# A change to a kernel

A Trainium2 kernel in raw Bass. Each change is traced through the code before it is run; then its result is given, and at the end why.

## The inputs

From the reference program:

~~~python
D_MODEL = 1024
BATCH = 1
SEQ = 512
DEPTH = 1
CHUNK = 64
Q_BLOCK = 128
POOL_WIDTH = D_MODEL // 2
POOL_WINDOWS = (2, 4, 8, 16)
N_POOL_GROUPS = len(POOL_WINDOWS)
POOL_GROUP = POOL_WIDTH // N_POOL_GROUPS
SB_HEAD_DIM = 64
SB_HEADS = (D_MODEL // 2) // SB_HEAD_DIM
SB_WIDTH = SB_HEADS * SB_HEAD_DIM
IN_WIDTH = POOL_WIDTH + 3 * SB_WIDTH
N_BRANCHES = 2
D_FF = 4 * D_MODEL
RMS_EPS = 1e-6
DEPTH_2 = 2
N_META = 16
N_A_LAYERS = DEPTH_2 // 2
N_B_LAYERS = DEPTH_2 - N_A_LAYERS
NORM_EPS = 1e-6
GDN_QK_HEADS = 8
GDN_V_HEADS = 16
GDN_DK = 128
GDN_DV = 128
GDN_CONV = 4
GDN_CHUNK = 64
GDN_QK_W = GDN_QK_HEADS * GDN_DK
GDN_V_W = GDN_V_HEADS * GDN_DV
GDN_CONV_W = 2 * GDN_QK_W + GDN_V_W
GDN_IN_W = GDN_CONV_W + GDN_V_W + 2 * GDN_V_HEADS
MLA_HEADS = 16
MLA_NOPE = 128
MLA_ROPE = 64
MLA_V = 128
MLA_Q_RANK = 256
MLA_KV_RANK = 128
MLA_QK = MLA_NOPE + MLA_ROPE
MLA_V_W = MLA_HEADS * MLA_V
MLA_IN_W = MLA_Q_RANK + MLA_V_W
ROPE_THETA = 10000.0
def setup_inputs(seed=0):
    out = dict(first_inputs(seed))
    for name, value in second_inputs(seed + 1).items():
        if name != "x":
            out[name + "_2"] = value
    return out
def setup_inputs(seed=0):
    import zlib
    import numpy as np
    out = dict(_drawn_inputs(seed))
    spreads = {}
    factors = {'pool_scale': 3.732,
     'b_gate': 8.0,
     'g_post_mix': 3.021,
     'g_pre_mlp': 3.278,
     'g_post_mlp': 3.426,
     'pre_norm_2': 2.696,
     'post_norm_2': 3.822,
     'gdn_out_norm_2': 5.064,
     'kv_norm_2': 5.725,
     'kv_latent_norm_2': 5.904,
     'mla_q_latent_norm_2': 8.0}
    for name, (base, spread) in spreads.items():
        noise = np.random.default_rng([zlib.crc32(name.encode()), seed]).standard_normal(out[name].shape)
        drawn = base * np.exp(spread * noise) if base else spread * noise
        out[name] = __import__('jax').numpy.asarray(drawn.astype(out[name].dtype))
    for name, factor in factors.items():
        out[name] = (out[name] * factor).astype(out[name].dtype)
    return out
~~~

## The kernel

This version passes the check below. Parts that the changes do not touch are left out, as marked.

~~~python
import concourse.bass as bass
import numpy as np
from concourse import mybir
from contextlib import ExitStack
F32 = mybir.dt.float32
FR = mybir.dt.float32r
BF16 = mybir.dt.bfloat16
ALU = mybir.AluOpType
ACT = mybir.ActivationFunctionType
AX = mybir.AxisListType
P = 128
D = 1024
KT = D // P
SEQ, META = 512, 16
T = META + SEQ
HALF = T // 2
# ... lines 17 to 19 left out
NG = 4
HG = 4
UNITS = tuple((2 * p + a, i) for p in range(2) for a, i in
              ((0, 0), (1, 2), (0, 1), (1, 3), (1, 0), (0, 2), (1, 1), (0, 3)))
CHUNKS = 5
LATER = CHUNKS - 1
# ... lines 26 to 32 left out
P_GDN = P_FF + 64
P_KV = P_GDN + 64
# ... lines 35 to 47 left out
BLK = 16
# ... lines 49 to 75 left out
def two(ap):
    return ap.rearrange("p (a b) -> p a b", a=2)
def build(nc, A, out):
    ctx = ExitStack()
    with ctx:
# ... lines 81 to 84 left out
        with nc.sbuf_tensor("y_late", [P, KT * T], FR) as late:
            YX = late[:].rearrange("p (h k t) -> p h k t", h=2, k=4)
        X = sb("x_res", KT * T)[:].rearrange("p (k t) -> p k t", k=KT)
        x_home = nc.dram_tensor("x_home", (P, KT, T), F32).ap()
# ... lines 89 to 93 left out
        def level_mask(l, n):
            at = mats[0:n, META_LEVELS, BLK * l:BLK * (l + 1)] if n == META else \
# ... lines 96 to 122 left out
        F = sb("work", 9408)
        with nc.sbuf_tensor("y_split", [P, 2 * KT * T], FR) as yt:
            Y = yt[:].rearrange("p (h k t) -> p h k t", h=2, k=KT)
# ... lines 126 to 132 left out
        PS = ctx.enter_context(nc.psum_tensor("ps", [P, 8, 512], F32))
        def acc2(b):
            return PS[:, b:b + 2, 0:HALF]
# ... lines 136 to 141 left out
        NK = norm_scratch(F, 4224, T)
# ... lines 143 to 173 left out
        accT = F[:, 0:KT * T].rearrange("p (k t) -> p k t", k=KT)
# ... lines 175 to 237 left out
        def sem(name):
            if name not in sems:
                sems[name] = ctx.enter_context(nc.semaphore(name))
            return sems[name]
        landed = [sem(f"landed{i}") for i in range(RING)]
        hi_ready = sem("hi_ready")
        lo_ready = sem("lo_ready")
        used = sem("panel_used")
        def mat(i, n=P):
            return mats[0:n, i, 0:n]
        def col(name, i=0, n=P):
            return cols[0:n, COL[name] + i:COL[name] + i + 1]
        def turn(p, i, length):
            return p if i is None else p + i * length
        def split_high(act, p, i=None, length=0):
            s = p % RING
            rounds = 16 * (p // RING + 1)
            act.wait_ge(landed[s], rounds if i is None else rounds + i * (16 * length // RING))
            if p >= RING:
                act.wait_ge(used, turn(p - RING + 1, i, length))
            act.activation(wsp[:, s, 0, :], raw[:, s, :], ACT.Copy).then_inc(hi_ready, 1)
# ... lines 259 to 263 left out
        def mm3(pe, o, wh, wl, xh, xl, start, stop):
            pe.matmul(o, wh, xh, start=start, stop=False)
            pe.matmul(o, wh, xl, start=False, stop=False)
            return pe.matmul(o, wl, xh, start=False, stop=stop)
        def mm3t(pe, b, wh, wl, x, k, start, stop):
            for a in range(2):
                c = slice(a * HALF, (a + 1) * HALF)
                last = mm3(pe, PS[:, b + a, 0:HALF], wh, wl, x[:, 0, k, c], x[:, 1, k, c], start, stop)
            return last
        def panel(p, kt):
            s = p % RING
            c = slice(kt * P, (kt + 1) * P)
            return wsp[:, s, 0, c], wsp[:, s, 1, c]
        def tile_512(pe, p, b, x, i=None, length=0, x_ready=None, signal=True):
# ... lines 278 to 283 left out
            last.then_inc(used, 1)
        def tile_T(pe, p, b, x, i=None, length=0, x_ready=None):
            pe.wait_ge(lo_ready, turn(p + 1, i, length))
            for kt in range(KT):
                if x_ready is not None:
                    pe.wait_ge(*split_ready(x_ready, kt + 1))
                last = mm3t(pe, b, *panel(p, kt), x, kt, kt == 0, kt == KT - 1)
            last.then_inc(used, 1)
        NORMS = ["n1", "nA", "n2", "nB", "n3", "nC", "n4", "nD"]
        SPLITS = ["n1", "n2", "n3", "n4", "n5"]
        SCALED = ["n1", "n3"]
        ADDS = ["nA", "nB", "nC", "nD"]
        ON_PE = ["n3", "n4"]
        ON_DVE = ["n1", "nA", "n2", "nB", "nC", "nD"]
        POOL_ADDS = (3, 5, 7)
        DVE_ADDS = (0, 1, 2, 4, 6)
        COUNTED = {"norm_sq": (NORMS, KT), "norm_ln": (NORMS, 1), "norm_rs": (NORMS, 1), "norm_acc": (ON_PE, KT),
                   "norm_sum": (ON_DVE, KT - 2), "norm_mean": (ON_DVE, 1), "norm_branch": (ADDS, KT),
                   "norm_added": (ADDS, len(DVE_ADDS)), "norm_added_pool": (ADDS, len(POOL_ADDS)),
# ... lines 303 to 309 stand in the diff
        def split_ready(tag, k):
            return sem("norm_lo"), nth("norm_lo", tag, k)
        def added(tag, k):
            if k in POOL_ADDS:
                return sem("norm_added_pool"), nth("norm_added_pool", tag, POOL_ADDS.index(k) + 1)
            return sem("norm_added"), nth("norm_added", tag, DVE_ADDS.index(k) + 1)
        def squares_read(tag, k):
            if tag in ON_PE:
                return sem("norm_acc"), nth("norm_acc", tag, k + 1)
            return sem("norm_sum"), nth("norm_sum", tag, max(1, k))
        def norm_square(act, tag, src, N, kt, ready=None):
            if ready is not None:
                act.wait_ge(*ready(kt))
            if kt >= 2:
                act.wait_ge(*squares_read(tag, kt - 2))
            act.activation(N["sq"][kt % 2], src(kt), ACT.Square).then_inc(sem("norm_sq"), 1)
        def norm_squares(act, tag, src, N, ready=None):
            for kt in range(KT):
                norm_square(act, tag, src, N, kt, ready)
        def norm_sum_step(dve, tag, N, kt):
            dve.wait_ge(sem("norm_sq"), nth("norm_sq", tag, kt + 1))
            if kt > 1:
                dve.wait_ge(*squares_read(tag, kt - 1))
            dve.tensor_tensor(N["sum"], N["sq"][0] if kt == 1 else N["sum"], N["sq"][kt % 2],
                              ALU.add).then_inc(sem("norm_sum"), 1)
        def norm_sum(dve, tag, N):
            for kt in range(1, KT - 1):
                norm_sum_step(dve, tag, N, kt)
        def norm_mean(pe, tag, N, wide, b=4, m=MEAN_D):
            if tag in ON_PE:
                for kt in range(KT):
                    pe.wait_ge(sem("norm_sq"), nth("norm_sq", tag, kt + 1))
                    for a in range(2 if wide else 1):
                        w = HALF if wide else SEQ
                        last = pe.matmul(PS[:, b + a, 0:w], mat(m), N["sq"][kt % 2][:, a * w:(a + 1) * w],
                                         start=kt == 0, stop=kt == KT - 1)
                    last.then_inc(sem("norm_acc"), 1)
                return
            pe.wait_ge(*squares_read(tag, KT - 2))
            parts = ((b, slice(0, HALF)), (b + 1, slice(HALF, T))) if wide else ((b, slice(0, SEQ)),)
            for bank_, r in parts:
                pe.matmul(PS[:, bank_, 0:r.stop - r.start], mat(m), N["sum"][:, r], start=True, stop=False,
                          skip_group_check=True)
            pe.wait_ge(sem("norm_sq"), nth("norm_sq", tag, KT))
            for bank_, r in parts:
                last = pe.matmul(PS[:, bank_, 0:r.stop - r.start], mat(m), N["sq"][(KT - 1) % 2][:, r],
                                 start=False, stop=True, skip_group_check=True)
            last.then_inc(sem("norm_mean"), 1)
        def norm_rsqrt(act, tag, N, wide, b=4, to=None):
            if tag in ON_PE:
                act.wait_ge(*squares_read(tag, KT - 1))
            else:
                act.wait_ge(sem("norm_mean"), nth("norm_mean", tag, 1))
            src = acc2(b) if wide else PS[:, b, :]
            dst = two(N["rs"]) if wide else N["rs"]
            act.activation(dst, src, ACT.Ln, bias=col("eps")).then_inc(sem("norm_ln"), 1)
            act.wait_ge(sem("norm_ln"), nth("norm_ln", tag, 1))
            act.activation(N["rs"] if to is None else to, N["rs"], ACT.Exp, scale=-0.5).then_inc(sem("norm_rs"), 1)
        def norm_apply(dve, tag, src, gain, N, lo_at, need=None):
            dve.wait_ge(sem("norm_rs"), nth("norm_rs", need or tag, 1))
# ... lines 370 to 373 left out
                    dve.scalar_tensor_tensor(out=N["tmp"][kt % 2], in0=src(kt), scalar=col(gain, kt),
                                             in1=N["rs"], op0=ALU.mult, op1=ALU.mult)\
                       .then_inc(sem("norm_scaled"), 1)
                if kt:
                    dve.wait_ge(sem("norm_hi"), nth("norm_hi", tag, kt))
                    dve.tensor_tensor(lo_at(1, kt - 1), N["tmp"][(kt - 1) % 2],
                                      lo_at(0, kt - 1).bitcast(F32), ALU.subtract)\
                       .then_inc(sem("norm_lo"), 1)
# ... lines 382 to 384 left out
                act.activation(at(0, kt), N["tmp"][kt % 2], ACT.Copy).then_inc(sem("norm_hi"), 1)
        def norm_add(dve, tag, src, gain, N, c, rs):
            dve.wait_ge(sem("norm_rs"), nth("norm_rs", tag, 1))
# ... lines 388 to 390 left out
                dve.scalar_tensor_tensor(out=N["tmp"][kt % 2], in0=src(kt), scalar=col(gain, kt),
                                         in1=rs, op0=ALU.mult, op1=ALU.mult)\
                   .then_inc(sem("norm_branch"), 1)
                if kt in DVE_ADDS:
                    dve.wait_ge(sem("norm_branch"), nth("norm_branch", tag, kt + 1))
                    dve.tensor_tensor(X[:, kt, c], X[:, kt, c], N["tmp"][kt % 2], ALU.add)\
                       .then_inc(sem("norm_added"), 1)
            dve.wait_ge(*added(tag, KT - 1))
        def gained_high(act, tag, kt, dst, src, gain, ready=None):
            if ready is not None:
                act.wait_ge(*ready)
            act.activation(dst, src, ACT.Copy, scale=col(gain, kt)).then_inc(sem("norm_hi"), 1)
        def gained_low(dve, tag, kt, dst, src, gain, hi):
            dve.wait_ge(sem("norm_hi"), nth("norm_hi", tag, kt + 1))
            dve.scalar_tensor_tensor(out=dst, in0=src, scalar=col(gain, kt), in1=hi.bitcast(F32),
                                     op0=ALU.mult, op1=ALU.subtract).then_inc(sem("norm_lo"), 1)
        def norm_add_odd(pool, tag, N, c):
            for kt in POOL_ADDS:
                pool.wait_ge(sem("norm_branch"), nth("norm_branch", tag, kt + 1))
                pool.tensor_tensor(X[:, kt, c], X[:, kt, c], N["tmp"][1], ALU.add)\
                    .then_inc(sem("norm_added_pool"), 1)
        REAL, ALL = slice(META, T), slice(0, T)
# ... lines 413 to 437 left out
        def sigmoid(act, count, buf, out_ap):
            act.wait_ge(sem("sig_min"), count)
            act.activation(buf, buf, ACT.Ln, bias=1.0).then_inc(sem("sig_ln"), 1)
            act.wait_ge(sem("sig_ln"), count)
            act.activation(out_ap, buf, ACT.Exp, scale=-1.0).then_inc(sem("sigmoid"), 1)
# ... lines 443 to 445 left out
        def joined(ap, l, odd):
            if len(ap.shape) == 2:
                return ap.rearrange("p (q two b) -> p q two b", two=2, b=2 ** l)[:, :, odd, :]
            return ap.rearrange("p h (q two b) -> p h q two b", two=2, b=2 ** l)[:, :, :, odd, :]
        def gst(i, n, k):
            return i * n + k
        TAIL_HALVES = (slice(0, SEQ // 2), slice(SEQ // 2, SEQ))
# ... lines 453 to 459 stand in the diff
            return sem("norm_sq"), nth("norm_sq", "nD", KT * h + k + 1)
        def tail_sum(h, k):
            return sem("norm_sum"), nth("norm_sum", "nD", (KT - 2) * h + max(1, k))
        def tail_mean(h):
            return sem("norm_mean"), nth("norm_mean", "nD", h + 1)
        def tail_root(name, h):
            return sem(name), nth(name, "nD", h + 1)
        def tail_branch(h, k):
            return sem("norm_branch"), nth("norm_branch", "nD", KT * h + k + 1)
        def tail_done(h, k):
            if k in POOL_ADDS:
                return sem("norm_added_pool"), nth("norm_added_pool", "nD", len(POOL_ADDS) * h + POOL_ADDS.index(k) + 1)
            return sem("norm_added"), nth("norm_added", "nD", len(DVE_ADDS) * h + DVE_ADDS.index(k) + 1)
        MIX_HALVES = (slice(0, SEQ // 2), slice(SEQ // 2, SEQ))
        MIX_WHOLE = 4
        MIX_BANKS = (4, 5, 6, 7, 0, 1, 2, 3)
        def mix_tokens(h):
            return slice(META + MIX_HALVES[h].start, META + MIX_HALVES[h].stop)
# ... lines 478 to 482 left out
            return sem("norm_sq"), nth("norm_sq", "nA", j + 1 if j < MIX_WHOLE else j + 4 * h + 1)
        def mix_sum(h, j):
            return sem("norm_sum"), nth("norm_sum", "nA", j if j < MIX_WHOLE else j + 3 * h)
        def mix_mean(h):
            return sem("norm_mean"), nth("norm_mean", "nA", h + 1)
        def mix_root(name, h):
            return sem(name), nth(name, "nA", h + 1)
        def mix_branch(h, k):
            return sem("norm_branch"), nth("norm_branch", "nA", KT * h + k + 1)
        def mix_added(h, k):
            if k in POOL_ADDS:
                return sem("norm_added_pool"), nth("norm_added_pool", "nA", len(POOL_ADDS) * h + POOL_ADDS.index(k) + 1)
            return sem("norm_added"), nth("norm_added", "nA", len(DVE_ADDS) * h + DVE_ADDS.index(k) + 1)
        def mix_high(h, k):
            return sem("norm_hi"), nth("norm_hi", "n2", KT * h + k + 1)
        def mix_low(h, k):
            return sem("norm_lo"), nth("norm_lo", "n2", KT * h + k + 1)
        def two_passes(g, c):
            return g > 0 and 0 < c < LATER
        def square_high(g, c):
            whole = sum(CHUNKS + sum(two_passes(b, d) for d in range(CHUNKS)) for b in range(g))
            return sem("g_sqo"), whole + sum(1 + two_passes(g, d) for d in range(c + 1))
# ... lines 505 to 510 stand in the diff
        @block.sync
        def _(sp):
            for q in range(4):
                sp.dma_start(X[:, 2 * q:2 * q + 2, META:T], A["x"][:, 2 * q:2 * q + 2, :]).then_inc(x_part(q), 16)
            sp.dma_start(cols[:, :], A["cols"]).then_inc(sem("consts_in"), 16)
            sp.dma_start(mats[:, 0:NEG_TRIL_16, :], A["mats"][:, 0:NEG_TRIL_16, :]).then_inc(sem("consts_in"), 16)
# ... lines 517 to 520 left out
            sp.dma_start(X[:, :, 0:META], A["meta"]).then_inc(sem("late_in"), 16)
# ... lines 522 to 525 left out
            def refill(p, i=None, length=0):
                sp.wait_ge(lo_ready, turn(p + 1, i, length))
# ... lines 528 to 594 left out
        def _(pool):
# ... lines 596 to 604 left out
                    pool.tensor_tensor(X[:, k, c], X[:, k, c], N1["tmp"][1][:, MIX_HALVES[h]], ALU.add)\
                        .then_inc(sem("norm_added_pool"), 1)
# ... lines 607 to 619 left out
            def gdn_group(g, first):
# ... lines 621 to 624 left out
                def eliminate(k):
                    n = BLK - 1 - k
                    tmp = lane_tmp[:, 0:n * k].rearrange("p (i j) -> p i j", j=k)
# ... lines 628 to 666 left out
                    pool.wait_ge(sem("z_lo"), gst(g, 4, 0))
# ... lines 668 to 674 left out
                pool.tensor_tensor(TN[0][0:META, :, 0:META],
                                   mats[0:META, IDENT:IDENT + 1, 0:META].to_broadcast([META, HG, META]),
                                   C0[0][0:META, :, 0:META], ALU.subtract).then_inc(sem("g_t0"), 1)
                for k in range(3, NM):
                    mask(k)
                pool.wait_ge(sem("g_t16"), gst(g, LATER, LATER))
                low(8)
                for c in range(CHUNKS):
                    attend_mask(c)
                for j in range(9, 12 if first else 16):
                    low(j)
# ... lines 686 to 692 stand in the diff
            def mla_group(g, first):
                for j in range(MLA_FIRST if first else 12):
                    p, i, length = mla_panel(j, g)
                    split_low(pool, p + AHEAD, i, length)
            mla_loop(pool, mla_group)
            for p in range(PANELS - 4 + AHEAD, PANELS):
                split_low(pool, p)
            for h, r in enumerate(TAIL_HALVES):
                for k in POOL_ADDS:
                    pool.wait_ge(*tail_branch(h, k))
                    pool.tensor_tensor(X[:, k, real(r)], X[:, k, real(r)], N2r["tmp"][1][:, r], ALU.add)\
                        .then_inc(sem("norm_added_pool"), 1)
        @block.scalar
        def _(act):
            act.preload_act_table_set("natural_log_exp_and_others")
            norm_squares(act, "n1", lambda k: X[:, k, REAL], N1, ready=lambda k: (x_part(k // 2), 16))
            act.wait_ge(sem("consts_in"), 32)
            act.activation(ones_r[:, 0, :], mats[:, NEG_TRI, :], ACT.Copy).then_inc(sem("const_act"), 1)
# ... lines 711 to 820 left out
                act.activation(N1["sq"][j % 2][:, r], mixf[:, j, r], ACT.Square).then_inc(sem("norm_sq"), 1)
# ... lines 822 to 825 left out
                   .then_inc(sem("norm_ln"), 1)
                act.wait_ge(*mix_root("norm_ln", h))
                act.activation(N1["rs"][:, r], N1["rs"][:, r], ACT.Exp, scale=-0.5).then_inc(sem("norm_rs"), 1)
# ... lines 829 to 832 left out
                   .then_inc(sem("norm_hi"), 1)
# ... lines 834 to 923 left out
            def gdn_group(g, first):
# ... lines 925 to 946 left out
                    act.activation(two(l2r[t % 2]), acc2(6), ACT.Ln, bias=col("eps")).then_inc(sem("l2_ln"), 1)
                    act.wait_ge(sem("l2_ln"), c)
                    act.activation(l2r[t % 2], l2r[t % 2], ACT.Exp, scale=-0.5).then_inc(sem("l2_rs"), 1)
                def decays(c):
# ... lines 951 to 955 left out
                    for h in range(HG):
                        act.activation(e[:, h, :], PS[0:n, DECAY_BANK[c], h * P:h * P + n], ACT.Abs,
                                       scale=1.0 if c else -1.0,
                                       bias=smg[0:n, 2, c, h:h + 1]).then_inc(sem("g_eabs"), 1)
# ... lines 960 to 1050 left out
                def norm_o(c):
                    n = tokens(c)[1]
                    at = gst(g, CHUNKS, c + 1)
# ... lines 1054 to 1056 left out
                    act.activation(RO[:, :, 0:n], bank(2, n), ACT.Ln, bias=col("eps"),
                                   scale=-1.0 / P if two_passes(g, c) else 1.0).then_inc(sem("g_oln"), 1)
# ... lines 1059 to 1072 left out
                for c in range(CHUNKS):
                    n = tokens(c)[1]
                    at = gst(g, CHUNKS, c + 1)
# ... lines 1076 to 1090 left out
                    act.wait_ge(sem("g_o"), at)
                    act.activation(SQO[:, :, 0:n], bank(4, n), ACT.Square).then_inc(sem("g_sqo"), 1)
                    if two_passes(g, c):
                        count = square_high(g, c)[1]
                        act.wait_ge(sem("g_sqo"), count - 1)
                        act.wait_ge(sem("g_store"), at - 1)
                        act.activation(sq_hi[:, :, 0:n], SQO[:, :, 0:n], ACT.Copy).then_inc(sem("g_sqo"), 1)
                    if c < 4:
                        sigmoid_z(c)
                norm_o(CHUNKS - 1)
                if first:
                    act.wait_ge(sem("x_moved"), 32)
                else:
                    p, i, length = gdn_panel(15, g)
                    act.wait_ge(used, turn(p + 1, i, length))
# ... lines 1106 to 1133 stand in the diff
            act.activation(NK["sq"][0], rt[1], ACT.Square).then_inc(sem("lat_act"), 1)
            split_high(act, P_KV + 4)
            act.wait_ge(sem("lat_pe"), 1)
            act.activation(two(rt[0]), acc2(0), ACT.Ln, bias=col("eps")).then_inc(sem("lat_act"), 1)
            act.wait_ge(sem("lat_act"), 2)
            act.activation(rt[0], rt[0], ACT.Exp, scale=-0.5).then_inc(sem("lat_act"), 1)
            act.wait_ge(sem("lat_dve"), 6)
            act.activation(qsq[0], qlat[0], ACT.Square).then_inc(sem("lat_act"), 1)
            act.wait_ge(sem("lat_dve"), 7)
            act.activation(ckv[:, 0, :], rt[1], ACT.Copy).then_inc(sem("lat_act"), 1)
            act.activation(gate_rs, NK["rs"][:, META:T], ACT.Copy).then_inc(sem("lat_act"), 1)
            split_high(act, P_KV + 5)
            act.wait_ge(sem("lat_dve"), 9)
            act.activation(qsq[1], qlat[1], ACT.Square).then_inc(sem("lat_act"), 1)
            act.wait_ge(sem("lat_pe"), 2)
            act.activation(qrs, PS[:, 3, :], ACT.Ln, bias=col("eps")).then_inc(sem("lat_act"), 1)
            act.wait_ge(sem("lat_act"), 8)
            act.activation(qrs, qrs, ACT.Exp, scale=-0.5).then_inc(sem("lat_act"), 1)
# ... lines 1152 to 1226 left out
                act.activation(N2r["sq"][k % 2][:, r], accT[:, k, real(r)], ACT.Square).then_inc(sem("norm_sq"), 1)
# ... lines 1228 to 1230 left out
                act.activation(N2r["rs"][:, r], PS[:, 0, r], ACT.Ln, bias=col("eps")).then_inc(sem("norm_ln"), 1)
                act.wait_ge(*tail_root("norm_ln", h))
                act.activation(tail_rs(h), N2r["rs"][:, r], ACT.Exp, scale=-0.5).then_inc(sem("norm_rs"), 1)
# ... lines 1234 to 1241 left out
        def _(dve):
# ... lines 1243 to 1355 left out
                    dve.wait_ge(sem("out_half"), j - MIX_WHOLE + 1)
# ... lines 1357 to 1360 left out
            def sum_mix(h, j):
                r = slice(0, SEQ) if j < MIX_WHOLE else MIX_HALVES[h]
                total = N1["sum"][:, r]
# ... lines 1364 to 1366 left out
                dve.tensor_tensor(total, N1["sq"][0][:, r] if j == 1 else total, N1["sq"][j % 2][:, r], ALU.add)\
                   .then_inc(sem("norm_sum"), 1)
# ... lines 1369 to 1373 left out
                dve.scalar_tensor_tensor(out=N1["tmp"][k % 2][:, r], in0=mixf[:, k, r], scalar=col("g_post_mix", k),
                                         in1=N1["rs"][:, r], op0=ALU.mult, op1=ALU.mult)\
                   .then_inc(sem("norm_branch"), 1)
                if k in DVE_ADDS:
                    dve.wait_ge(*mix_branch(h, k))
                    dve.tensor_tensor(X[:, k, c], X[:, k, c], N1["tmp"][k % 2][:, r], ALU.add)\
                       .then_inc(sem("norm_added"), 1)
# ... lines 1381 to 1385 left out
                   .then_inc(sem("norm_lo"), 1)
# ... lines 1387 to 1420 left out
            dve.wait_ge(sem("norm_rs"), nth("norm_rs", "n2", 1))
# ... lines 1422 to 1428 left out
                    dve.scalar_tensor_tensor(out=relu[b], in0=PS[:, m % 4, :], scalar=0.0, in1=N1["rs"],
                                             op0=ALU.max, op1=ALU.mult).then_inc(sem("ff_relu"), 1)
# ... lines 1431 to 1445 left out
            dve.memset(tiny[:, 8:9], 0.0).then_inc(sem("g_add"), 8)
# ... lines 1447 to 1478 left out
            def gdn_group(g, first):
# ... lines 1480 to 1514 left out
                def gram(b, c):
                    if c == 0:
                        return PS[0:META, b, 0:2 * P].rearrange("p (h n) -> p h n", h=2)[:, :, 0:META]
                    at = 2 * P * ((c - 1) % 2)
# ... lines 1519 to 1678 left out
                       .then_inc(sem("z_lo"), 1)
# ... lines 1680 to 1685 left out
                        dve.wait_ge(sem("out_half"), 4 + gst(g, 4, m // 2 + 1 - 4))
                    dve.wait_ge(sem("g_add"), gst(g, 8, m + 1 - 8))
                    dve.tensor_tensor(two(accT[:, m, :]), two(accT[:, m, :]), acc2(6), ALU.add)\
                       .then_inc(sem("g_add"), 1)
                def square_low(c):
                    n = tokens(c)[1]
                    at = gst(g, CHUNKS, c + 1)
# ... lines 1693 to 1696 left out
                for c in range(CHUNKS):
                    o, n = tokens(c)
                    at, later = gst(g, CHUNKS, c + 1), gst(g, LATER, c)
# ... lines 1700 to 1740 left out
                    if c < LATER:
                        dve.wait_ge(sem("g_su"), gst(g, LATER, c + 1))
                        if c:
                            dve.wait_ge(sem("g_s1"), gst(g, LATER - 1, c))
                            dve.tensor_tensor(S, SD, bank(5, P, P), ALU.add).then_inc(sem("g_s"), 1)
# ... lines 1746 to 1753 left out
                gate_y(1, LATER)
                gate_y(2, LATER)
                add_out(7)
                low_y(0)
                gate_y(3, LATER)
                low_y(1)
# ... lines 1760 to 1795 stand in the diff
            dve.wait_ge(used, P_KV + 2)
            dve.wait_ge(sem("norm_rs"), nth("norm_rs", "n4", 1))
            dve.tensor_tensor(two(rt[1]), acc2(0), two(NK["rs"]), ALU.mult).then_inc(sem("lat_dve"), 1)
            low_in(6)
            low_in(7)
            dve.wait_ge(sem("rows_moved"), 16 + 64 * NG + 16)
            dve.tensor_tensor(two(rk[0]), acc2(2), two(rope[:, 0, :]), ALU.mult).then_inc(sem("lat_dve"), 1)
            for a, b in ROTATED:
                last = dve.tensor_tensor(two(rk[1][b, :]), PS[a, 2:4, 0:HALF], two(rope[a, 1, :]), ALU.mult)
            last.then_inc(sem("lat_dve"), 1)
            dve.wait_ge(sem("lat_dve"), 3)
            dve.tensor_tensor(rk[0], rk[0], rk[1], ALU.add).then_inc(sem("lat_dve"), 1)
            dve.wait_ge(sem("lat_dve"), 4)
            dve.tensor_tensor(krope, rk[0], NK["rs"], ALU.mult).then_inc(sem("lat_dve"), 1)
            def scaled_latent(t):
                dve.wait_ge(used, P_KV + 2 + t + 1)
                dve.tensor_tensor(qlat[t], PS[:, 6 + t, :], NK["rs"][:, META:T], ALU.mult).then_inc(sem("lat_dve"), 1)
# ... lines 1813 to 1831 left out
                   .then_inc(sem("z_lo"), 1)
            def mla_group(g, first):
# ... lines 1834 to 1841 left out
                for q in range(2):
# ... lines 1843 to 1853 left out
                    dve.tensor_tensor(QR[:, q, :], rq[0], rq[1], ALU.add)\
# ... lines 1855 to 1862 left out
                def gate_y(t):
                    dve.wait_ge(sem("z_silu"), gst(g, 4, 16 + t + 1))
                    dve.wait_ge(sem("m_oev"), gst(g, 16, UNITS.index((t, 3 if t % 2 == 0 else 1)) + 1))
                    dve.tensor_tensor(mz[t], QN[:, t, :], mz[t], ALU.mult).then_inc(sem("z_y"), 1)
                def add_out(m):
# ... lines 1868 to 1874 stand in the diff
                for u in range(17):
                    if u < 16:
                        b, i, at = u % 2, UNITS[u][1], gst(g, 16, u + 1)
                        dve.wait_ge(sem("m_s"), at)
                        s_ap = PS[:, 4 + 2 * b, 0:META + P * (i + 1)] if i < 3 else acc2(4 + 2 * b)
                        dve.tensor_reduce(tiny[:, 4 + b:5 + b], s_ap, AX.X if i < 3 else AX.XY, ALU.max)\
                           .then_inc(sem("m_mx"), 1)
                        dve.wait_ge(sem("m_mx"), at)
# ... lines 1883 to 1886 left out
                    if u in (1, 3, 4, 5) and not first:
                        t = (1, 3, 4, 5).index(u)
# ... lines 1889 to 1926 left out
            def tail_sum_step(h, k):
                r = TAIL_HALVES[h]
                total = N2r["sum"][:, r]
# ... lines 1930 to 1932 left out
                dve.tensor_tensor(total, N2r["sq"][0][:, r] if k == 1 else total, N2r["sq"][k % 2][:, r],
                                  ALU.add).then_inc(sem("norm_sum"), 1)
            def tail_norm(h, k):
                r = TAIL_HALVES[h]
                c, tmp = real(r), N2r["tmp"][k % 2][:, r]
# ... lines 1938 to 1962 left out
        def _(pe):
# ... lines 1964 to 2090 left out
            def mean_mix(h):
# ... lines 2092 to 2094 left out
                pe.matmul(PS[:, b, 0:SEQ // 2], mat(MEAN_D), N1["sum"][:, r], start=True, stop=False,
                          skip_group_check=True)
                pe.wait_ge(*mix_sq(h, KT - 1))
                pe.matmul(PS[:, b, 0:SEQ // 2], mat(MEAN_D), N1["sq"][(KT - 1) % 2][:, r], start=False, stop=True,
                          skip_group_check=True).then_inc(sem("norm_mean"), 1)
# ... lines 2100 to 2189 left out
            def gdn_group(g, first):
                def ready(j):
# ... lines 2192 to 2218 left out
                def grams(b, c, t):
                    o, n = tokens(c)
                    for q in range(2):
                        if c == 0:
                            dst = PS[0:n, 4, (t + q) * P:(t + q) * P + n]
                        else:
                            at = (2 * ((c - 1) % 2) + q) * P
# ... lines 2226 to 2448 left out
                def norm_o(c):
                    n = tokens(c)[1]
                    at = gst(g, CHUNKS, c + 1)
# ... lines 2452 to 2454 left out
                    total = PS[:, 2, :].rearrange("p (h n) -> p h n", h=HG)[:, :, 0:n]
# ... lines 2456 to 2478 left out
                for c in range(CHUNKS):
                    o, n = tokens(c)
                    at, later = gst(g, CHUNKS, c + 1), gst(g, LATER, c)
# ... lines 2482 to 2517 left out
                    if c:
                        pe.wait_ge(sem("g_qd"), later)
                        pe.wait_ge(sem("g_store"), at - 1)
                        for h in range(HG):
                            pe.matmul(quads(4, h, P, n), S[:, h, :], QD[:, h, 0:n], start=h == 0, stop=False,
                                      skip_group_check=True)
                    pe.wait_ge(sem("g_vns"), at)
# ... lines 2525 to 2533 left out
                    for h in range(HG):
                        last = pe.matmul(quads(4, h, P, n), VN[0:n, h, :], AT[c][0:n, h, 0:n],
                                         start=c == 0, stop=True, skip_group_check=True)
                    last.then_inc(sem("g_o"), 1)
                out_tile(6, 2)
                norm_o(CHUNKS - 1)
                out_tile(7)
# ... lines 2541 to 2571 stand in the diff
            for a in range(2):
                last = pe.matmul(PS[:, a, 0:HALF], mat(MEAN_128), NK["sq"][0][:, a * HALF:(a + 1) * HALF],
                                 start=True, stop=True)
            last.then_inc(sem("lat_pe"), 1)
            tile_512(pe, P_KV + 3, 7, HS)
            pe.wait_ge(sem("lat_act"), 7)
            pe.wait_ge(sem("lat_dve"), 5)
            for t in range(2):
                last = pe.matmul(PS[:, 3, :], mat(MEAN_256), qsq[t], start=t == 0, stop=t == 1)
            last.then_inc(sem("lat_pe"), 1)
            pe.wait_ge(sem("lat_dve"), 9)
            def mla_group(g, first):
                def panel_split(j):
                    p, i, length = mla_panel(j, g)
                    pe.wait_ge(lo_ready, turn(p + 1, i, length))
                def part(j, kt):
                    return panel(mla_panel(j, g)[0], kt)
                def fill_z(t, half):
# ... lines 2590 to 2728 left out
            def tail_average(h):
# ... lines 2730 to 2733 left out
                pe.matmul(PS[:, 0, r], mat(MEAN_D), N2r["sq"][(KT - 1) % 2][:, r], start=False, stop=True,
                          skip_group_check=True).then_inc(sem("norm_mean"), 1)
# ... lines 2736 to 2742 left out
def host_layout(inp):
# ... lines 2744 to 2807 left out
    order = [t for g in range(NG) for t in (8 + 2 * g, 9 + 2 * g, 2 * g, 2 * g + 1,
# ... lines 2809 to 2843 left out
~~~

## The check

Each version is built for the chip and then run in the instruction-level simulator with its race detector on. The run must end, and the outputs must be finite and agree with the reference within bounds. A version can fail by a data race, a semaphore race, a deadlock, NaN or inf, wrong values, a read of memory that it has not written, or a refusal by the build. The simulator fills memory that was never written with NaN and refuses most reads of bytes that still belong to an earlier tile. The race detector takes semaphore waits and drains, with what follows from them, as order. Queue order serves between TensorE's matmuls and transposes, except in the row-tile case below; on another engine it does not order a compute instruction's write after an earlier compute instruction's read, whatever the distance. It also counts as data races, when nothing orders them, two engines on one PSUM bank and 32-partition quadrant, reads included; two matmuls from different row tiles of one tiling mode into one bank and quadrant; and two Pool instructions in which different Q7 cores both read or both write the same 16 partitions, the cores being counted from each operand's start partition. A wait on an engine's compute instruction covers its earlier compute instructions. Most reads of SBUF or PSUM bytes last written under another tensor's name are refused, padding included.

## Change 1, to the kernel above

~~~diff
--- before.py
+++ after.py
@@ -303,7 +303,11 @@
                    "norm_hi": (SPLITS, KT), "norm_lo": (SPLITS, KT), "norm_scaled": (SCALED, KT)}
         MORE = {("norm_sq", "nA"): 4, ("norm_sum", "nA"): 3, ("norm_mean", "nA"): 1, ("norm_ln", "nA"): 1,
                 ("norm_rs", "nA"): 1, ("norm_branch", "nA"): KT, ("norm_added", "nA"): len(DVE_ADDS),
-                ("norm_added_pool", "nA"): len(POOL_ADDS), ("norm_hi", "n2"): KT, ("norm_lo", "n2"): KT}
+                ("norm_added_pool", "nA"): len(POOL_ADDS), ("norm_hi", "n2"): KT, ("norm_lo", "n2"): KT,
+                ("norm_sq", "nC"): 4, ("norm_sum", "nC"): 3, ("norm_mean", "nC"): 1, ("norm_ln", "nC"): 1,
+                ("norm_rs", "nC"): 1, ("norm_branch", "nC"): KT, ("norm_added", "nC"): len(DVE_ADDS),
+                ("norm_added_pool", "nC"): len(POOL_ADDS), ("norm_sq", "n4"): KT, ("norm_acc", "n4"): KT,
+                ("norm_hi", "n4"): KT, ("norm_lo", "n4"): KT}
         def nth(name, tag, k):
             tags, per = COUNTED[name]
             return sum(per + MORE.get((name, t), 0) for t in tags[:tags.index(tag)]) + k
@@ -453,7 +457,7 @@
         def real(r):
             return slice(META + r.start, META + r.stop)
         def tail_out(h, m):
-            return sem("out_half"), 4 + 4 * NG + 4 * (NG - 1) + KT * h + m + 1
+            return sem("out_half"), 8 + 4 * NG + 4 * (NG - 1) + KT * h + m + 1
         def tail_added(h, m):
             return sem("m_add"), 8 * NG + KT * h + m + 1
         def tail_sq(h, k):
@@ -505,6 +509,40 @@
         def square_low_ready(g, c):
             return sem("g_sq_lo"), sum(two_passes(b, d) for b in range(g + 1) for d in range(CHUNKS)
                                        if b < g or d <= c)
+        SUM_HALVES = (slice(0, HALF), slice(HALF, T))
+        SUM_WHOLE = 4
+        def sum_cols(h, j):
+            return slice(0, T) if j < SUM_WHOLE else SUM_HALVES[h]
+        def sum_bank(h, j):
+            return PS[:, j - SUM_WHOLE + (0 if h else 4), 0:HALF]
+        def sum_tile(h, j):
+            if j % 2 and (j < SUM_WHOLE or h):
+                return used, P_KV - 4 + j // 2 + 1
+            order = (0, 2) if j < SUM_WHOLE else ()
+            at = order.index(j) if order else 2 + (j - SUM_WHOLE if not h else 4 + (j - SUM_WHOLE) // 2)
+            return sem("out_half"), 4 + 4 * (NG - 1) + at + 1
+        def sum_added(h, j):
+            return sem("g_add"), 8 * NG + (j + 1 if j < SUM_WHOLE else j + 4 * h + 1)
+        def sum_sq(h, j):
+            return sem("norm_sq"), nth("norm_sq", "nC", j + 1 if j < SUM_WHOLE else j + 4 * h + 1)
+        def sum_summed(h, j):
+            return sem("norm_sum"), nth("norm_sum", "nC", j if j < SUM_WHOLE else j + 3 * h)
+        def sum_root(name, h):
+            return sem(name), nth(name, "nC", h + 1)
+        def sum_branch(h, k):
+            return sem("norm_branch"), nth("norm_branch", "nC", KT * h + k + 1)
+        def sum_done(h, k):
+            if k in POOL_ADDS:
+                return sem("norm_added_pool"), nth("norm_added_pool", "nC", len(POOL_ADDS) * h + POOL_ADDS.index(k) + 1)
+            return sem("norm_added"), nth("norm_added", "nC", len(DVE_ADDS) * h + DVE_ADDS.index(k) + 1)
+        def kv_high(h, k):
+            return sem("norm_hi"), nth("norm_hi", "n4", KT * h + k + 1)
+        def kv_low(h, k):
+            return sem("norm_lo"), nth("norm_lo", "n4", KT * h + k + 1)
+        def kv_sq(h, k):
+            return sem("norm_sq"), nth("norm_sq", "n4", KT * h + k + 1)
+        def kv_summed(h, k):
+            return sem("norm_acc"), nth("norm_acc", "n4", KT * h + k + 1)
         def x_part(q):
             return sem("x_moved") if q == 3 else sem(f"x_in{q}")
         block = ctx.enter_context(nc.Block())
@@ -686,7 +724,12 @@
             gdn_groups(gdn_group)
             for t in range(4):
                 split_low(pool, P_KV - 4 + AHEAD + t)
-            norm_add_odd(pool, "nC", NK, ALL)
+            for h in range(2):
+                c = SUM_HALVES[h]
+                for k in POOL_ADDS:
+                    pool.wait_ge(*sum_branch(h, k))
+                    pool.tensor_tensor(X[:, k, c], X[:, k, c], NK["tmp"][1][:, c], ALU.add)\
+                        .then_inc(sem("norm_added_pool"), 1)
             pool.memset(F[:, 0:KT * T], 0.0).then_inc(sem("acc_zero"), 1)
             for p in range(P_KV + AHEAD, P_MLA + AHEAD):
                 split_low(pool, p)
@@ -1106,28 +1149,64 @@
                 for t in range(4):
                     high_y(t)
             gdn_groups(gdn_group)
-            def square_out(k):
-                norm_square(act, "nC", lambda m: accT[:, m, :], NK, k, lambda m: (sem("g_add"), 8 * NG + m + 1))
+            def square_out(h, j):
+                c = sum_cols(h, j)
+                act.wait_ge(*sum_added(h, j))
+                if j >= 2:
+                    act.wait_ge(*sum_summed(h, max(1, j - 2)))
+                act.activation(NK["sq"][j % 2][:, c], accT[:, j, c], ACT.Square).then_inc(sem("norm_sq"), 1)
+            def root_out(h):
+                c = SUM_HALVES[h]
+                act.wait_ge(sem("norm_mean"), nth("norm_mean", "nC", h + 1))
+                act.activation(NK["rs"][:, c], PS[:, 4 + h, 0:HALF], ACT.Ln, bias=col("eps")).then_inc(sem("norm_ln"), 1)
+                act.wait_ge(*sum_root("norm_ln", h))
+                act.activation(NK["rs"][:, c], NK["rs"][:, c], ACT.Exp, scale=-0.5).then_inc(sem("norm_rs"), 1)
+            def high_kv(h, k):
+                c = SUM_HALVES[h]
+                act.wait_ge(*sum_done(h, k))
+                act.activation(Y[:, 0, k, c], X[:, k, c], ACT.Copy, scale=col("kv_norm", k)).then_inc(sem("norm_hi"), 1)
+            def square_kv(h, k):
+                c = SUM_HALVES[h]
+                act.wait_ge(*sum_done(h, k))
+                if k >= 2:
+                    act.wait_ge(*kv_summed(h, k - 2))
+                act.activation(NK["sq"][k % 2][:, c], X[:, k, c], ACT.Square).then_inc(sem("norm_sq"), 1)
             split_high(act, P_KV - 2)
             split_high(act, P_KV - 1)
-            for k in range(6):
-                square_out(k)
-                if k in (1, 3):
-                    split_high(act, P_KV + k // 2)
+            for j in range(SUM_WHOLE):
+                square_out(0, j)
+                if j in (1, 3):
+                    split_high(act, P_KV + j // 2)
+            for j in range(SUM_WHOLE, KT):
+                square_out(0, j)
+            act.wait_ge(*sum_tile(0, KT - 1))
+            act.dma_start(X[:, 0:2, SUM_HALVES[0]], x_home[:, 0:2, SUM_HALVES[0]]).then_inc(sem("x_in0"), 16)
+            act.dma_start(X[:, 2:KT, SUM_HALVES[0]], x_home[:, 2:KT, SUM_HALVES[0]]).then_inc(sem("x_in1"), 16)
+            square_out(1, 4)
+            root_out(0)
+            square_out(1, 5)
+            square_out(1, 6)
             act.wait_ge(used, P_KV)
-            act.dma_start(X[:, 0:2, :], x_home[:, 0:2, :]).then_inc(sem("x_in0"), 16)
-            act.dma_start(X[:, 2:KT, :], x_home[:, 2:KT, :]).then_inc(sem("x_in1"), 16)
-            square_out(6)
-            square_out(7)
-            norm_rsqrt(act, "nC", NK, True)
+            act.dma_start(X[:, :, SUM_HALVES[1]], x_home[:, :, SUM_HALVES[1]]).then_inc(sem("x_in2"), 16)
+            square_out(1, 7)
+            high_kv(0, 0)
+            square_kv(0, 0)
+            high_kv(0, 1)
+            root_out(1)
+            square_kv(0, 1)
             act.wait_ge(sem("g_gr2"), LATER * NG)
             act.dma_start(rope, A["rope"]).then_inc(sem("rows_moved"), 16)
-            split_high(act, P_KV + 2)
+            for k in range(2, KT):
+                high_kv(0, k)
+                square_kv(0, k)
+                if k == 4:
+                    split_high(act, P_KV + 2)
             for k in range(KT):
-                gained_high(act, "n4", k, Y[:, 0, k, :], X[:, k, :], "kv_norm", ready=added("nC", k))
-                norm_square(act, "n4", lambda m: X[:, m, :], NK, k)
+                high_kv(1, k)
+                square_kv(1, k)
             for k in range(KT):
                 gained_high(act, "n5", k, HS[:, 0, k, REAL], X[:, k, REAL], "pre_norm_1")
+            act.wait_ge(*kv_summed(1, KT - 1))
             norm_rsqrt(act, "n4", NK, True, b=6)
             split_high(act, P_KV + 3)
             act.wait_ge(sem("lat_dve"), 1)
@@ -1760,36 +1839,66 @@
                 low_y(2)
                 low_y(3)
             gdn_groups(gdn_group)
-            for m in range(8):
-                if m % 2:
-                    dve.wait_ge(used, P_KV - 4 + m // 2 + 1)
-                else:
-                    dve.wait_ge(sem("out_half"), 4 + 4 * (NG - 1) + m // 2 + 1)
-                dve.wait_ge(sem("g_add"), 8 * (NG - 1) + m + 1)
-                dve.tensor_tensor(two(accT[:, m, :]), two(accT[:, m, :]), acc2(2 * (m % 2)), ALU.add)\
-                   .then_inc(sem("g_add"), 1)
-                if m >= 2:
-                    norm_sum_step(dve, "nC", NK, m - 1)
-            def low_kv(k):
-                gained_low(dve, "n4", k, Y[:, 1, k, :], X[:, k, :], "kv_norm", Y[:, 0, k, :])
+            def take_out(h, j):
+                c = sum_cols(h, j)
+                dve.wait_ge(*sum_tile(h, j))
+                if j < SUM_WHOLE or not h:
+                    dve.wait_ge(sem("g_add"), 8 * (NG - 1) + j + 1)
+                a, b = (two(accT[:, j, :]), acc2(2 * (j % 2))) if j < SUM_WHOLE else (accT[:, j, c], sum_bank(h, j))
+                dve.tensor_tensor(a, a, b, ALU.add).then_inc(sem("g_add"), 1)
+            def sum_out(h, j):
+                c = sum_cols(h, j)
+                total = NK["sum"][:, c]
+                dve.wait_ge(*sum_sq(h, j))
+                if j > 1:
+                    dve.wait_ge(*sum_summed(h, j - 1))
+                dve.tensor_tensor(total, NK["sq"][0][:, c] if j == 1 else total, NK["sq"][j % 2][:, c], ALU.add)\
+                   .then_inc(sem("norm_sum"), 1)
+            def add_layer(h, k):
+                c = SUM_HALVES[h]
+                dve.wait_ge(*sum_root("norm_rs", h))
+                if k >= 2:
+                    dve.wait_ge(*sum_done(h, k - 2))
+                dve.scalar_tensor_tensor(out=NK["tmp"][k % 2][:, c], in0=accT[:, k, c], scalar=col("post_norm_0", k),
+                                         in1=NK["rs"][:, c], op0=ALU.mult, op1=ALU.mult)\
+                   .then_inc(sem("norm_branch"), 1)
+                if k in DVE_ADDS:
+                    dve.wait_ge(sem("x_in2" if h else "x_in1" if k > 1 else "x_in0"), 32)
+                    dve.wait_ge(*sum_branch(h, k))
+                    dve.tensor_tensor(X[:, k, c], X[:, k, c], NK["tmp"][k % 2][:, c], ALU.add)\
+                       .then_inc(sem("norm_added"), 1)
+            def low_kv(h, k):
+                c = SUM_HALVES[h]
+                dve.wait_ge(*kv_high(h, k))
+                dve.scalar_tensor_tensor(out=Y[:, 1, k, c], in0=X[:, k, c], scalar=col("kv_norm", k),
+                                         in1=Y[:, 0, k, c].bitcast(F32), op0=ALU.mult, op1=ALU.subtract)\
+                   .then_inc(sem("norm_lo"), 1)
             def low_in(k):
                 gained_low(dve, "n5", k, HS[:, 1, k, REAL], X[:, k, REAL], "pre_norm_1", HS[:, 0, k, REAL])
-            dve.wait_ge(sem("norm_rs"), nth("norm_rs", "nC", 1))
+            for j in range(KT):
+                take_out(0, j)
+                if j >= 2:
+                    sum_out(0, j - 1)
+            take_out(1, 4)
+            take_out(1, 5)
+            sum_out(1, 4)
+            add_layer(0, 0)
+            take_out(1, 6)
+            sum_out(1, 5)
+            add_layer(0, 1)
+            low_kv(0, 0)
+            take_out(1, 7)
+            sum_out(1, 6)
+            for k in range(2, KT):
+                add_layer(0, k)
+                low_kv(0, k - 1)
+            low_kv(0, KT - 1)
             for k in range(KT):
+                add_layer(1, k)
                 if k >= 2:
-                    dve.wait_ge(*added("nC", k - 2))
-                dve.scalar_tensor_tensor(out=NK["tmp"][k % 2], in0=accT[:, k, :], scalar=col("post_norm_0", k),
-                                         in1=NK["rs"], op0=ALU.mult, op1=ALU.mult)\
-                   .then_inc(sem("norm_branch"), 1)
-                if k in DVE_ADDS:
-                    dve.wait_ge(sem("x_in1" if k > 1 else "x_in0"), 32)
-                    dve.wait_ge(sem("norm_branch"), nth("norm_branch", "nC", k + 1))
-                    dve.tensor_tensor(X[:, k, :], X[:, k, :], NK["tmp"][k % 2], ALU.add).then_inc(sem("norm_added"), 1)
-                if k % 2:
-                    if k > 1:
-                        low_kv(k - 2)
-                    low_kv(k - 1)
-            low_kv(KT - 1)
+                    low_kv(1, k - 2)
+            low_kv(1, KT - 2)
+            low_kv(1, KT - 1)
             dve.memset(tiny[:, 8:9], 0.0).then_inc(sem("m_add"), 8)
             for k in range(6):
                 low_in(k)
@@ -1868,7 +1977,7 @@
                     if m % 2:
                         panel_used(7 + m // 2)
                     else:
-                        dve.wait_ge(sem("out_half"), gst(g, 4, 4 + 4 * NG + m // 2 + 1 - 4))
+                        dve.wait_ge(sem("out_half"), gst(g, 4, 8 + 4 * NG + m // 2 + 1 - 4))
                     dve.wait_ge(sem("m_add"), gst(g, 8, m + 1 - 8))
                     dve.tensor_tensor(accT[:, m, REAL], accT[:, m, REAL], PS[:, FILL[m % 2], :], ALU.add)\
                        .then_inc(sem("m_add"), 1)
@@ -2541,31 +2650,54 @@
             gdn_groups(gdn_group)
             pe.wait_ge(sem("g_vb"), CHUNKS * NG)
             pe.wait_ge(sem("g_oln"), CHUNKS * NG)
-            for t in range(4):
-                pe.wait_ge(lo_ready, P_KV - 4 + t + 1)
-                for half in range(2):
-                    m = 2 * t + half
-                    if m >= 2:
-                        pe.wait_ge(sem("g_add"), 8 * NG + m - 1)
-                    for kt in range(4):
-                        if m == 0:
-                            pe.wait_ge(sem("z_lo"), 4 * NG - 4 + kt + 1)
-                        last = mm3t(pe, 2 * half, *panel(P_KV - 4 + t, 4 * half + kt), YX, kt, kt == 0, kt == 3)
-                    last.then_inc(used if half else sem("out_half"), 1)
-            norm_mean(pe, "nC", NK, True)
+            def sum_product(h, j):
+                pe.wait_ge(lo_ready, P_KV - 4 + j // 2 + 1)
+                if 2 <= j < SUM_WHOLE:
+                    pe.wait_ge(*sum_added(0, j - 2))
+                if h:
+                    pe.wait_ge(*sum_added(0, 2 + (j - SUM_WHOLE) // 2))
+                for kt in range(4):
+                    if j == 0:
+                        pe.wait_ge(sem("z_lo"), 4 * NG - 4 + kt + 1)
+                    w = panel(P_KV - 4 + j // 2, 4 * (j % 2) + kt)
+                    if j < SUM_WHOLE:
+                        last = mm3t(pe, 2 * (j % 2), *w, YX, kt, kt == 0, kt == 3)
+                    else:
+                        c = SUM_HALVES[h]
+                        last = mm3(pe, sum_bank(h, j), *w, YX[:, 0, kt, c], YX[:, 1, kt, c], kt == 0, kt == 3)
+                last.then_inc(sum_tile(h, j)[0], 1)
+            def mean_out(h):
+                c, o = SUM_HALVES[h], PS[:, 4 + h, 0:HALF]
+                pe.wait_ge(*sum_added(0, SUM_WHOLE + h))
+                pe.wait_ge(*sum_summed(h, KT - 2))
+                pe.matmul(o, mat(MEAN_D), NK["sum"][:, c], start=True, stop=False, skip_group_check=True)
+                pe.wait_ge(*sum_sq(h, KT - 1))
+                pe.matmul(o, mat(MEAN_D), NK["sq"][(KT - 1) % 2][:, c], start=False, stop=True,
+                          skip_group_check=True).then_inc(sem("norm_mean"), 1)
+            for j in range(KT):
+                sum_product(0, j)
+            sum_product(1, 4)
+            sum_product(1, 5)
+            mean_out(0)
+            sum_product(1, 6)
+            sum_product(1, 7)
             pe.wait_ge(lo_ready, P_KV + 2)
-            pe.wait_ge(sem("norm_rs"), nth("norm_rs", "nC", 1))
-            for kt in range(KT):
-                pe.wait_ge(*split_ready("n4", kt + 1))
-                for t in range(2):
-                    last = mm3t(pe, 2 * t, *panel(P_KV + t, kt), Y, kt, kt == 0, kt == KT - 1)
-                    if kt == KT - 1:
-                        last.then_inc(used, 1)
-                pe.wait_ge(sem("norm_sq"), nth("norm_sq", "n4", kt + 1))
-                for a in range(2):
-                    last = pe.matmul(PS[:, 6 + a, 0:HALF], mat(MEAN_D), NK["sq"][kt % 2][:, a * HALF:(a + 1) * HALF],
-                                     start=kt == 0, stop=kt == KT - 1)
-                last.then_inc(sem("norm_acc"), 1)
+            for h in range(2):
+                c = SUM_HALVES[h]
+                for kt in range(KT):
+                    pe.wait_ge(*kv_low(h, kt))
+                    if kt == 0:
+                        pe.wait_ge(*sum_added(1, SUM_WHOLE + 2 + h))
+                    for t in range(2):
+                        last = mm3(pe, PS[:, 2 * t + h, 0:HALF], *panel(P_KV + t, kt), Y[:, 0, kt, c], Y[:, 1, kt, c],
+                                   kt == 0, kt == KT - 1)
+                        if h and kt == KT - 1:
+                            last.then_inc(used, 1)
+                    pe.wait_ge(*kv_sq(h, kt))
+                    pe.matmul(PS[:, 6 + h, 0:HALF], mat(MEAN_D), NK["sq"][kt % 2][:, c],
+                              start=kt == 0, stop=kt == KT - 1).then_inc(sem("norm_acc"), 1)
+                    if not h and kt == 1:
+                        mean_out(1)
             pe.wait_ge(sem("norm_ln"), nth("norm_ln", "n4", 1))
             tile_512(pe, P_KV + 2, 6, HS, x_ready="n5")
             pe.wait_ge(sem("lat_act"), 1)
~~~

### Trace

1. The hunks in order.
- MORE: counts for "nC" and "n4" grow (norm_sq nC by 4, norm_mean nC by 1, n4 counts doubled).
- tail_out: base 4 becomes 8.
- New helpers: SUM_HALVES, sum_tile, sum_bank and others, over banks 0 to 7, `used`, out_half, g_add and the norm semaphores.
- Pool: nC adds done in halves on NK tmp[1] and X.
- Act: squares, roots, X reload in three DMAs (x_in0, x_in1, x_in2), kv highs and squares in halves.
- DVE: take_out, sum_out, add_layer, low_kv in halves.
- MLA add_out: out_half base raised by 4.
- PE: sum_product, mean_out and the n4 loop in halves, banks 0 to 7.

2. Does out_half still count right? It stands at 4+4*3 = 16 before the tail. sum_product increments out_half for (0,0), (0,2), (0,4), (0,5), (0,6), (0,7), (1,4), (1,6): eight. sum_tile gives (0,0) 17, (0,2) 18, (0,4) to (0,7) 19 to 22, (1,4) 23 and (1,6) 24. The end is 24 = 8+4*NG, the base that both tail_out and the MLA add_out now use. `used` is incremented by (0,1), (0,3), (1,5), (1,7), for P_KV-3 to P_KV. Panel P_KV-2 serves j=4 and 5, whose last product is (1,5). Counts agree.

3. Are PSUM banks reused safely? Products j=0..3 alternate acc2(0) and acc2(2). Products (0,4) to (0,7) write banks 4, 5, 6, 7. Could the group's last add_out(7) still read banks 6 and 7? sum_product(0,2) waits `sum_added(0, 0)`, g_add 33, a DVE instruction after every add_out, and PE reaches (0,6) later. (1,4) writes bank 0 and (1,5) bank 1 after `sum_added(0, 2)`; (1,6) and (1,7) write banks 2 and 3 after sum_added(0,3). mean_out(h) writes bank 4+h after sum_added(0,4+h), which has read it. The n4 half 0 writes banks 0, 2 and 6 after `sum_added(1, 6)`; half 1 writes 1, 3 and 7 after sum_added(1,7). These close.

4. Does the early X reload collide with YX? Both have 8*T columns per partition; where X is placed in the freed "y_late" bytes, X's first-half columns are YX's first-half columns. The first two DMAs follow `act.wait_ge(*sum_tile(0, KT - 1))`, out_half 22, after which products read only columns HALF:T. The third follows `act.wait_ge(used, P_KV)`. Each of x_in0, x_in1 and x_in2 had 16 and reaches 32. DVE waits x_in0 at k=0, x_in1 at k=2 and x_in2 at (1,0), before the branches the Pool waits for. The Trainium skill's DMA page says that only the full increment shows the data landed, and DVE waits for that full increment.

5. Scratch reuse in the squares: (1,4) rewrites the second half of sq[0], last filled by whole j=2 and read by sum 2. Its wait is `sum_summed(1, 2)`, the nC offset 5, so it is covered. (1,6) waits for offset 7, which is sum_out(1,4). (1,7) waits for offset 8. mean_out(0) reads sq[1] first half; root_out(0) waits for that mean before square_kv(0,1) may overwrite it. No collision.

6. Does the chain progress through the whole tiles? DVE order is take (0,0), take (0,1), take (0,2), sum (0,1), and onward to take (0,7), sum (0,6). Act's square (0,j) waits for take (0,j) and, for j >= 2, for sum max(1,j-2). For j=2 the wait is sum 1, which needs squares 0 and 1 only. For j=7 it is sum 5, which DVE reaches after take (0,6). PE needs only g_add from DVE here, so this part flows. The refills of P_KV and P_KV+1 depend on RING and AHEAD, whose values are left out.

7. The second half: PE runs (1,4), (1,5), mean_out(0), (1,6), (1,7). mean_out(0) needs sum (0,6) and square (0,7); both come before `root_out(0)` on Act. DVE's sum (1,4), behind take (1,4) and take (1,5), then needs square (1,4), issued before root_out(0). Act gets mean 1, takes squares (1,5) and (1,6), waits `used` P_KV, and square (1,7) follows take (1,7). For square (1,6) it needs take (1,6), which DVE issues after add_layer(0,0); that needs root 0 and the x_in0 DMA, both already issued. For take (1,7), DVE's low_kv(0,0) stands before it and needs kv_high(0,0). Act issues high_kv(0,0) after square_out(1,7), and square_out(1,7) waits `sum_added(1, 7)`, which is take_out(1,7).

8. That is a cycle to check exactly. The DVE lines are:
`add_layer(0, 1)` / `low_kv(0, 0)` / `take_out(1, 7)`.
low_kv begins `dve.wait_ge(*kv_high(h, k))`, norm_hi at n4 offset 1. The only increment to that value is Act's high_kv(0,0). The Act lines are:
`square_out(1, 7)` / `high_kv(0, 0)`.
square_out begins `act.wait_ge(*sum_added(h, j))`; for (1,7) it is g_add 8*NG+7+4+1 = 44. DVE's g_add increments from 32 are eight for h=0, then (1,4) 41, (1,5) 42, (1,6) 43, (1,7) 44. At low_kv(0,0) the value is 43. Act waits for 44 and DVE waits for the high, so neither moves.

9. Can another engine supply either value? g_add before the tail is fixed at 32: take_out(0,0) itself waits for 8*3+1 = 25, and the old code read tile m at 8*NG+m+1. n4's highs have norm_hi values past all earlier tags, because nth sums n1, n2 with its extra KT, and n3. No printed line for Pool or PE increments either one. The stall does not depend on timing.

10. A second question on PE: at h=0, kt=1 it waits `kv_sq(0, 1)` before `mean_out(1)`. Act's order is high_kv(0,1), `root_out(1)`, `square_kv(0, 1)`. root_out(1) waits for the second nC norm_mean, incremented only by mean_out(1). kv_sq(0,1) is n4 offset 2, and only square_kv(0,0) has incremented by then. PE waits for the square, Act for the mean: an independent cycle, even if the first were absent.

11. Remaining: the Pool memset of accT follows sum_branch(1,7), behind all DVE reads, and Act's squares are ordered through norm_rs. Operands stay on engines allowed their memory, and Pool touches no PSUM. No earlier race was found.

12. Weighing: two certain circular waits, met on every schedule. The first is between DVE's low_kv(0,0) and Act's square_out(1,7); the second is between PE's kv_sq(0,1) and Act's root_out(1). Banks, counts and reloads otherwise close. The forecast is a deadlock.

Verdict before the run: it deadlocks (chance of passing: 2 in 100).

### Result

The version deadlocked.

~~~text
DeadlockException: Deadlock detected!
simulate(): machine quiescent with 19 timeline(s) still parked — deadlock:
  core 0 I-16716: parked on SemWait { wait: SyncWait { sync_type: semaphore, id: 220, ant_name: Some("norm_lo"), wait_mode: sem_ge_imm, wait_value: Some(33), wait_reg: None }, receive_overhead_ns: 12 }
  core 0 I-18299: parked on SemWait { wait: SyncWait { sync_type: semaphore, id: 105, ant_name: Some("lo_ready"), wait_mode: sem_ge_reg, wait_value: None, wait_reg: Some("SP_tmp_363") }, receive_overhead_ns: 0 }
  core 0 I-3721: parked on SemWait { wait: SyncWait { sync_type: semaphore, id: 203, ant_name: Some("g_add"), wait_mode: sem_ge_imm, wait_value: Some(44), wait_reg: None }, receive_overhead_ns: 4 }
[cut]
~~~

## Trying a fix

Step 8 found it: g_add 44 is Act's `square_out(1, 7)`, and norm_lo 33 is PE waiting for DVE's stalled `low_kv(0, 0)`. The cut message does not show step 10's second cycle, at `root_out(1)`. Each pair needs its independent, supplying call first.

~~~diff
--- before.py
+++ after.py
@@ -1193,6 +1193,6 @@
             square_kv(0, 0)
             high_kv(0, 1)
+            square_kv(0, 1)
             root_out(1)
-            square_kv(0, 1)
             act.wait_ge(sem("g_gr2"), LATER * NG)
             act.dma_start(rope, A["rope"]).then_inc(sem("rows_moved"), 16)
@@ -1887,6 +1887,6 @@
             sum_out(1, 5)
             add_layer(0, 1)
+            take_out(1, 7)
             low_kv(0, 0)
-            take_out(1, 7)
             sum_out(1, 6)
             for k in range(2, KT):
~~~

`take_out(1, 7)` needs only PE's products, so g_add reaches 44 before DVE waits for the high. `square_kv(0, 1)` writes the first half of sq[1], whose read by mean_out(0) root_out(0) has covered; mean_out(1) reads the other half. All counts keep their order. The remaining risk is a race in left-out overlays, or a later wait that the deadlock hid, such as one on the panel ring; the printed waits show neither. Chance of passing: 82 in 100.

The patched version passed the check.

The run confirms both reorderings together; neither was run alone, so the second cycle was never met by itself, and the patched version was not run on a chip. The patch cures the fault and keeps every half and reload. It gives up only the places of `low_kv(0, 0)`, now one take later, and of `root_out(1)`, now behind `square_kv(0, 1)`. Issuing Act's `high_kv(0, 0)` before `square_out(1, 7)`, or `mean_out(1)` at kt == 0, would by the printed lines break the first or the second cycle respectively.

## Why change 1 failed

The rule comes from the code: each queue holds its later instructions behind an unmet wait, so a wait's producer may not stand behind a wait that the waiting queue itself feeds later, directly or through other queues. Before the change, DVE took all eight tiles before any low, and PE finished norm_mean before its n4 loop. A chip would hang too, since the Trainium skill's page on debugging hangs names unsatisfiable semaphore waits as a cause.

The trace in hindsight. The forecast was right. Step 8 decided it, and its 44 against 43 recounts correctly. Step 5 is false in "`sum_summed(1, 2)`, the nC offset 5": j = 2 is below `SUM_WHOLE`, so the offset is 2. That still covers the read of sq[0], so its conclusion holds. Step 6's "PE needs only g_add from DVE here" is not exact: `sum_product(0, 0)` also waits z_lo, which DVE increments in the group before, so that part still flows.

Step 10's second cycle is real in the printed order, but the first stops the run before it, so no run met it, and step 12's "met on every schedule" is false of the second. The patched version lacks it, since `square_kv(0, 1)` precedes `root_out(1)` there.

Step 4's overlap of X and YX rests on left-out placement, and step 6 leaves RING and AHEAD open. The patched version's pass settles for the simulator only that neither makes it fail.

To carry over. When a phase is split into halves and interleaved across engines, list each queue's order and check, for every wait, that its producer does not stand behind another wait fed, directly or through other queues, by an instruction later on the waiting queue. Go on after the first cycle, since reordered queues may hold another.
